# A change to a kernel

A Trainium2 kernel in raw Bass. Each change is traced through the code before it is run; then its result is given, and at the end why.

## The inputs

From the reference program:

~~~python
D_MODEL = 1024
BATCH = 1
SEQ = 128
DEPTH = 2
DEC_BATCH = 1
DEC_SEQ = 512
PAST_LEN = 128
GRID_W = 64
ATT_HEADS = 8
ATT_QK_DIM = 64
ATT_V_DIM = 2 * ATT_QK_DIM
ATT_QK_WIDTH = ATT_HEADS * 2 * ATT_QK_DIM
ATT_WIDTH = ATT_HEADS * ATT_V_DIM
ROPE_BASE = 10000.0
ROPE_AXIS_DIM = ATT_QK_DIM // 2
Q_BLOCK = 128
CONV_WIDTH = D_MODEL
CONV_K = 3
REC_HEADS = 8
REC_DK = 128
REC_DV = D_MODEL // REC_HEADS
REC_KW = REC_HEADS * REC_DK
REC_WIDTH = REC_HEADS * REC_DV
REC_CHUNK = 32
N_BRANCH = 3
PEER_HEADS = 8
PEER_N_KEYS = 128
PEER_N_EXPERTS = PEER_N_KEYS * PEER_N_KEYS
PEER_KEY_DIM = 256
PEER_HALF = PEER_KEY_DIM // 2
PEER_TOPK = 16
PEER_BLOCK = 128
LN_EPS = 1e-5
DEEPNORM_ALPHA = (2 * DEPTH) ** 0.25
DEEPNORM_BETA = (8 * DEPTH) ** -0.25
IN_SIZES = (ATT_QK_WIDTH, ATT_QK_WIDTH, ATT_WIDTH,
            CONV_WIDTH, CONV_WIDTH, CONV_WIDTH,
            REC_KW, REC_KW, REC_KW, REC_WIDTH, REC_WIDTH,
            N_BRANCH * D_MODEL)
W_IN_COLS = sum(IN_SIZES)
~~~

The reference program's inputs, by name, type and shape:

~~~text
x_prompt: float32 [1, 128, 1024]
x_sample: float32 [1, 512, 1024]
c: float32 [1, 1024]
cache_attn_k: float32 [1, 2, 128, 8, 128]
cache_attn_v: float32 [1, 2, 128, 8, 128]
state_hgrn: float32 [1, 2, 2, 8, 128, 128]
c_ctx: float32 [1024]
mod_w: float32 [2, 1024, 6144]
mod_b: float32 [2, 6144]
w_in: float32 [2, 1024, 14336]
attn_lambda: float32 [2, 4, 64]
attn_subln: float32 [2, 128]
conv_w: float32 [2, 3, 1024]
conv_b: float32 [2, 1024]
rec_lb: float32 [2, 2, 1024]
rec_norm: float32 [2, 128]
w_branch: float32 [2, 3, 1024, 1024]
w_out: float32 [2, 1024, 1024]
ln_g: float32 [2, 2, 1024]
ln_b: float32 [2, 2, 1024]
peer_wq: float32 [2, 1024, 2048]
peer_keys: float32 [2, 8, 2, 128, 128]
peer_u: float32 [2, 16384, 1024]
peer_v: float32 [2, 16384, 1024]
~~~

## The kernel

This version passes the check below. Parts that the changes do not touch are left out, as marked.

~~~python
import math
from contextlib import ExitStack, contextmanager
import numpy as np
import concourse.bass as bass
from concourse import mybir
F32 = mybir.dt.float32
F32R = mybir.dt.float32r
U32 = mybir.dt.uint32
ALU = mybir.AluOpType
ACT = mybir.ActivationFunctionType
AX = mybir.AxisListType
P = 128
D = 1024
KT = D // P
DEPTH = 2
LAT = 512
CTX = 128
TOK = LAT + CTX
NB = TOK // P
CHUNK = 512
HALF = CHUNK // 2
HEADS = 8
QK = 64
SCALE = QK ** -0.5
LEVELS = 7
EXPERTS = 128 * 128
PH = 8
TOPK = 16
# ... lines 29 to 31 left out
TINY = 2.0 ** -63
# ... lines 33 to 35 left out
ZQ, ZK, ZV, ZB, ZC, ZX, RQ, RFF, RFB, RI, RG, ZG = 0, 2, 4, 6, 8, 10, 12, 14, 16, 18, 20, 22
class Steps:
    def __init__(self, eng, sem, base=0):
        self.eng, self.sem, self.base, self.n = eng, sem, base, 0
    def mark(self, ins):
        self.n += 1
        ins.then_inc(self.sem, 1)
        return self.base + self.n
    def __call__(self, ins):
        self.eng.wait_ge(self.sem, self.mark(ins))
@contextmanager
def stage(nc, *names):
    with ExitStack() as ctx:
        sems = [ctx.enter_context(nc.semaphore(n)) for n in names]
        nums = sorted(s.num for s in sems)
        starts = [n for n in nums if n - 1 not in nums]
        ends = [n + 1 for n in nums if n + 1 not in nums]
        with nc.Block(no_gpsimd_drain=True) as block:
            yield block, sems
        for a, b in zip(starts, ends):
            nc.all_engine_barrier(sems_to_clear=range(a, b))
class Job:
    def __init__(self, weights, act_split, channel_major, engine, evac, after_on=None, after=None, after_all=False):
        self.weights, self.act_split, self.channel_major = weights, act_split, channel_major
        self.engine, self.evac, self.after_on, self.after, self.after_all = engine, evac, after_on, after, after_all
        self.tiles = HALF // P if channel_major else NB
class Turn:
    def __init__(self, rows, out_split, column, ident):
        self.rows, self.out_split, self.column, self.ident = rows, out_split, column, ident
        self.tiles = NB
class Beside:
    names = ()
    def load(self, sp):
        pass
    def prepare(self, pool):
# ... lines 71 to 77 stand in the diff
def bank_pair(ps):
    return ps[:].rearrange("p (b n) -> p b n", b=2)[:, :, 0:TOK // 2]
def token_pair(row):
    return row.rearrange("p (b n) -> p b n", b=2)
def low_part(nc, low, full, high):
    return nc.vector.tensor_tensor(low, full, high.bitcast(F32), ALU.subtract)
def projections(nc, name, jobs, ring, beside=None, then=None):
    beside = beside or Beside()
    weighted = [job for job in jobs if isinstance(job, Job)]
    runs = [(job, e) for job in jobs for e in ((0, 1) if isinstance(job, Job) else (None,))]
    half_of, n_halves = {}, 0
    for r, (job, e) in enumerate(runs):
        if e is not None:
            half_of[r], n_halves = n_halves, n_halves + 1
    tiles = [(r, m) for r, (job, e) in enumerate(runs) for m in range(job.tiles)]
# ... lines 93 to 95 left out
    with ExitStack() as ctx:
# ... lines 97 to 99 left out
        with stage(nc, f"{name}_w0", f"{name}_w1", f"{name}_tile", f"{name}_free0", f"{name}_free1",
                   f"{name}_free2", f"{name}_free3", f"{name}_dve", f"{name}_act", f"{name}_high", f"{name}_low",
                   f"{name}_pool", f"{name}_turned",
                   f"{name}_next", *[f"{name}_{n}" for n in beside.names]) as (block, sems):
            w_loaded, tile_done, slot_free = sems[0:2], sems[2], sems[3:7]
            dve_steps, act_steps, high_done, low_done, pool_steps, turn_high = sems[7:13]
            next_in, beside.S = sems[13], sems[14:]
# ... lines 107 to 121 left out
            def _(sp):
                beside.load(sp)
                for c, job in enumerate(weighted[1:], 1):
                    if c >= 2:
                        sp.wait_ge(low_done, splits(2 * (c - 2) + 1))
                    sp.dma_start(ring[c % 2][:], job.weights).then_inc(w_loaded[c % 2], 16)
                beside.finish(sp)
                if then is not None:
                    assert len(weighted) % 2 == 0
                    sp.wait_ge(low_done, splits(2 * (len(weighted) - 2) + 1))
                    sp.dma_start(ring[0][:], then).then_inc(next_in, 16)
                    sp.wait_ge(next_in, 16)
            @block.tensor
            def _(pe):
                for t, (r, m) in enumerate(tiles):
                    job, ps = runs[r][0], psum[t % 4]
                    if isinstance(job, Turn):
                        pe.wait_ge(slot_free[t % 4], t // 4)
                        pe.wait_ge(beside.ready, m + 1)
# ... lines 141 to 147 left out
                    if m == 0 and i > 0:
                        pe.wait_ge(low_done, splits(i))
# ... lines 150 to 153 left out
                    if job.channel_major:
                        w_cols = slice(m * P, (m + 1) * P)
                        spans = [(512 * b, slice(TOK // 2 * b, TOK // 2 * (b + 1))) for b in range(2)]
                    else:
                        w_cols = slice(0, HALF)
                        spans = [(0, slice(m * P, (m + 1) * P))]
                    for at, toks in spans:
                        for k in range(KT):
                            if t == 0 and at == 0:
                                for p, (k0, k1) in enumerate(pieces(0)):
                                    if k == k0:
                                        pe.wait_ge(low_done, p + 1)
# ... lines 166 to 184 left out
            def _(act):
                def split(i):
                    for p, (k0, k1) in enumerate(pieces(i)):
                        if i >= 2:
                            act.wait_ge(w_loaded[i // 2 % 2], 16 * ((i // 2 + 1) // 2))
                        act.activation(w_high[i % 2][:, k0:k1, :], raw(i)[:, k0:k1, :], ACT.Copy).then_inc(high_done, 1)
# ... lines 191 to 196 stand in the diff
                            act.wait_ge(tile_done, t + 1)
                            act.activation(job.out_split[0][:, :, b * P:(b + 1) * P], eight(psum[t % 4]), ACT.Copy,
                                           scale=job.column).then_inc(turn_high, 1)
                        continue
                    for t, m in tiles_of(r):
# ... lines 202 to 209 left out
            def _(dve):
                def split(i):
                    for p, (k0, k1) in enumerate(pieces(i)):
                        dve.wait_ge(high_done, splits(i) if i else p + 1)
                        low_part(nc, w_low[i % 2][:, k0:k1, :], raw(i)[:, k0:k1, :], w_high[i % 2][:, k0:k1, :]).then_inc(low_done, 1)
# ... lines 215 to 218 left out
                for r, (job, e) in enumerate(runs):
# ... lines 220 to 226 left out
                    for t, m in tiles_of(r):
                        if job.engine == "vector":
                            dve.wait_ge(tile_done, t + 1)
                            empty(dve, job, e, t, m, steps).then_inc(slot_free[t % 4], 1)
                        elif job.after_on == "vector":
                            dve.wait_ge(slot_free[t % 4], t // 4 + 1)
                            job.after(steps, m, e)
# ... lines 234 to 239 stand in the diff
                step = Steps(pool, pool_steps)
                for t, (r, m) in enumerate(tiles):
                    job, e = runs[r]
# ... lines 243 to 248 stand in the diff
    def __init__(self, nc, ctx, name):
        self.nc = nc
        self.cond = ctx.enter_context(nc.sbuf_tensor(f"{name}_cond", [P, KT, 2], F32))
        self.csilu = ctx.enter_context(nc.sbuf_tensor(f"{name}_csilu", [P, KT, 32], F32))
        self.rows = ctx.enter_context(nc.sbuf_tensor(f"{name}_bias", [P, MOD_CHUNKS, P], F32))
        self.psum = ctx.enter_context(nc.psum_tensor(f"{name}_ps", [P, MOD_CHUNKS * P], F32))
# ... lines 255 to 258 left out
    def load_small(self, sp, T, l, zeroed, small_in):
        sp.wait_ge(zeroed, 2)
# ... lines 261 to 272 left out
    def clear(self, pool, zeroed):
        self.nc.gpsimd.memset(self.rows[:], 0.0).then_inc(zeroed, 1)
        self.nc.gpsimd.memset(self.csilu[:], 0.0).then_inc(zeroed, 1)
    def add_bias(self, summed):
        for j in range(3):
            bank = self.rows[:, 4 * j:4 * j + 4, :].rearrange("p a n -> p (a n)")
            self.nc.vector.tensor_tensor(bank, self.psum[:, 512 * j:512 * (j + 1)], bank, ALU.add).then_inc(summed, 1)
# ... lines 280 to 286 left out
def modulation(nc, l, T, ring):
    with ExitStack() as ctx:
# ... lines 289 to 291 left out
        with stage(nc, *[f"mod_w{i}" for i in range(n)], "mod_zero", "mod_in", "mod_silu", "mod_tile", "mod_sum", "mod_out") as (block, sems):
            w_loaded, (zeroed, small_in, silu_done, tile_done, summed, rows_out) = sems[0:n], sems[n:]
# ... lines 294 to 321 left out
def modulate_and_transpose(nc, l, T, x_src, h_split, ident, first_part, ring):
    high, low = h_split
    with ExitStack() as ctx:
# ... lines 325 to 327 left out
        with stage(nc, "mt_x", "mt_vec_in", "mt_dve", "mt_tp", "mt_high", "mt_low", "mt_first") as (
# ... lines 329 to 339 left out
            def _(dve):
# ... lines 341 to 344 left out
                for b in range(NB + 1):
# ... lines 346 to 349 left out
                    if b > 0:
                        dve.wait_ge(high_done, b)
# ... lines 352 to 368 left out
def merge_jobs(nc, l, T, branch, h_split, branch_split, sig, merged_t, merged_split=None):
    first = branch == 2
# ... lines 371 to 392 left out
def w_in(T, l, c):
    return T["w_in"][bass.ds(l, 1), c].rearrange("a p k n -> (a p) k n")
class ConvBeside(Beside):
    names = ("taps", "pads")
    def __init__(self, nc, taps, weights, u):
        self.nc, self.taps, self.weights, self.u = nc, taps, weights, u
# ... lines 399 to 406 left out
def conv_branch(nc, l, T, h_split, u, y, merged_t, ring):
    with ExitStack() as ctx:
        cw = ctx.enter_context(nc.sbuf_tensor("conv_w_sb", [P, KT, 4], F32))
        out_split = [ctx.enter_context(nc.sbuf_tensor(f"conv_out_{part}", [P, KT, TOK], F32R)) for part in ("high", "low")]
        beside = ConvBeside(nc, cw, T["conv"][bass.ds(l, 1)].rearrange("a p k n -> (a p) k n"), u)
# ... lines 412 to 447 left out
def attention(nc, l, T, h_split, o_tok, v_tok, ring, ident):
    with ExitStack() as ctx:
        def sb(name, shape):
            return ctx.enter_context(nc.sbuf_tensor(name, shape, F32))
        q_t, k_t = sb("att_q", [P, HEADS, TOK]), sb("att_k", [P, HEADS, TOK])
# ... lines 453 to 465 left out
def attention_core(nc, l, T, q_t, k_t, v_tok, o_tok, ring, ident):
    BLOCKS, KEYS = NB, LAT + CTX
    UNITS = HEADS * BLOCKS
    with ExitStack() as ctx:
        def sb(name, shape):
            return ctx.enter_context(nc.sbuf_tensor(name, shape, F32))
# ... lines 472 to 495 left out
        with stage(nc, "ac_in", "ac_lam", "ac_lexp", "ac_rot", "ac_rotused", "ac_rope", "ac_staged", "ac_score", "ac_bias",
# ... lines 497 to 500 left out
            def _(sp):
                one = bass.ds(l, 1)
# ... lines 503 to 512 left out
            def _(pe):
# ... lines 514 to 517 left out
                def scores(n):
# ... lines 519 to 522 left out
                    for m in range(2):
                        if n:
                            pe.wait_ge(exped, 2 * (n - 1) + m + 1)
                        rows = slice(QK * m, QK * m + QK)
# ... lines 527 to 538 left out
                def values(n):
# ... lines 540 to 545 left out
                    blocks = [0, 1, 2, 3, NB] if u < BLOCKS - 1 else [NB - 1]
                    for b, vb in enumerate(blocks):
                        rows = v_old[:, h * P:(h + 1) * P] if vb == NB else v_tok[:, vb, h * P:(h + 1) * P]
# ... lines 549 to 581 left out
            def _(act):
                def exps(n):
                    w = width(n)
                    for m in range(2):
                        act.wait_ge(biased, 2 * n + m + 1)
                        act.activation(prob[n % 2][:, m, 0:w], ps_s[:, m, 0:w], ACT.Exp, bias=bias[:, n % 2, m:m + 1], scale=-1.0,
                                       accum_out=rs[:, n % 2, m:m + 1]).then_inc(exped, 1)
                def take(n):
# ... lines 590 to 593 left out
                    act.activation(prob_t[n % 2][:, 0:w], ps_t[:, 0:w], ACT.Copy).then_inc(pt_ready, 1)
# ... lines 595 to 602 left out
            def _(dve):
# ... lines 604 to 612 left out
                def mix(n):
                    w, inv, pr = width(n), ri[:, n % 2, :], prob[n % 2]
                    dve.wait_ge(exped, 2 * n + 2)
# ... lines 616 to 619 left out
                    V.scalar_tensor_tensor(pr[:, 0, 0:w], pr[:, 1, 0:w], ratio[:, n % 2:n % 2 + 1], pr[:, 0, 0:w], ALU.mult, ALU.add).then_inc(mixed, 1)
                def store(n):
# ... lines 622 to 625 left out
                    V.tensor_scalar(o_tok[:, u, h * P:(h + 1) * P], ps_o[:, 0:P], ri[:, n % 2, 0:1], None, ALU.mult).then_inc(o_out, 1)
                dve.wait_ge(loaded, 16 * 7)
# ... lines 628 to 630 left out
                V.tensor_reduce(lam[:, 0:2], lam_pr[:], AX.X, ALU.add).then_inc(lam_sum, 1)
# ... lines 632 to 645 left out
class NormBeside(Beside):
    names = ("column", "ms", "root", "ready")
    def __init__(self, nc, ctx, name, o_tok, scratch, weight, factor):
        def sb(n, shape):
            return ctx.enter_context(nc.sbuf_tensor(f"{name}_{n}", shape, F32))
        self.nc, self.o_tok, self.scratch, self.weight, self.factor = nc, o_tok, scratch, weight, factor
        self.column, self.fac = sb("column", [P, 1]), sb("fac", [P, 1])
        self.ms, self.rstd = sb("ms", [P, NB * HEADS]), sb("rstd", [P, NB * HEADS])
# ... lines 654 to 656 left out
    def load(self, sp):
        sp.dma_start(self.column[:], self.weight).then_inc(self.S[0], 16)
        if self.factor is not None:
            sp.dma_start(self.fac[:], self.factor).then_inc(self.S[0], 16)
    def vector_first(self, dve, step):
        V, ms_done, root_done = self.nc.vector, self.S[1], self.S[2]
# ... lines 663 to 665 left out
        V.tensor_scalar(self.ms[:], self.ms[:], 1.0 / P, EPS, ALU.mult, ALU.add).then_inc(ms_done, 1)
        dve.wait_ge(self.S[0], 16 if self.factor is None else 32)
# ... lines 668 to 674 left out
    def scalar_after_half(self, act, i):
        if i == 0:
            act.wait_ge(self.S[1], 1)
            act.activation(self.rstd[:], self.ms[:], ACT.Sqrt).then_inc(self.S[2], 1)
class AttentionBeside(NormBeside):
    def normalise(self, step):
        for b in range(NB):
# ... lines 682 to 696 stand in the diff
        def channel(c):
            def evac(eng, ps, m, step):
                return nc.scalar.activation(token_pair(q_t[:, 4 * c + m, :]), bank_pair(ps), ACT.Silu)
            return evac
        def token(c):
            def evac(eng, ps, m, step, half):
                return nc.vector.tensor_copy(i_tok[:, m, half_cols(c, half)], ps[:, 0:HALF])
# ... lines 704 to 710 stand in the diff
                    return evac
                def refine(c):
                    def after(step, m, half):
                        at = half_cols(c, half)
                        step(nc.gpsimd.tensor_tensor(kk[:, m, at], kk[:, m, at], lb[:, 1, at], ALU.mult))
                        step.mark(nc.gpsimd.tensor_tensor(kk[:, m, at], kk[:, m, at], lb[:, 0, at], ALU.add))
                    return after
                jobs = []
                if d == 0:
# ... lines 720 to 728 stand in the diff
        gate = merged_t[:].rearrange("p k t -> p (k t)").rearrange("p (b n) -> p b n", b=NB)
        beside = NormBeside(nc, ctx, "recm", o_tok, sig.rearrange("p k t -> p (k t)")[:, 0:D],
                            T["rec_norm"][bass.ds(l, 1), :].rearrange("a p -> p a"), None)
        def gated(c):
            def evac(eng, ps, m, step, half):
                return nc.scalar.activation(gate[:, m, half_cols(c, half)], ps[:, 0:HALF], ACT.Silu)
            return evac
        def times_gate(c):
            def after(step, m, half):
# ... lines 738 to 742 left out
                if h == HEADS - 1:
                    last.then_inc(beside.ready, 1)
            return after
        jobs = [Job(w_in(T, l, RG + c), h_split, False, "scalar", gated(c), "vector", times_gate(c)) for c in range(2)]
# ... lines 747 to 749 left out
class MixerEnd(AttentionBeside):
# ... lines 751 to 754 left out
        self.ring, self.mod_rows, self.output = ring, mod_rows, output
    def finish(self, sp):
# ... lines 757 to 763 left out
        for i in range(2):
            sp.wait_ge(self.low_done, self.split_of(self.output + i))
            sp.dma_start(self.ring[i][:], self.mod_rows(i)).then_inc(done, 16)
        sp.wait_ge(done, 16 * (NB + 2))
def attention_out(nc, l, T, h_split, o_tok, sig, merged_t, y_tok, x_tok, rows, ring, ident):
    with ExitStack() as ctx:
        branch_split = [ctx.enter_context(nc.sbuf_tensor(f"att_out_{part}", [P, KT, TOK], F32R)) for part in ("high", "low")]
        scratch = sig[:, KT // 2:, :].rearrange("p k t -> p (k t)")[:, 0:D]
        beside = MixerEnd(nc, ctx, "attm", o_tok, scratch, T["subln"][bass.ds(l, 1), :].rearrange("a p -> p a"),
# ... lines 773 to 776 left out
        def evac(c):
            def f(eng, ps, m, step, half):
                cols = half_cols(c, half)
                if c == 0 and half == 0 and m == 0:
                    eng.wait_ge(beside.S[4], 32)
# ... lines 782 to 788 left out
def prepare(nc, T, ident):
    with ExitStack() as ctx:
        def sb(name, shape):
            return ctx.enter_context(nc.sbuf_tensor(name, shape, F32))
        lb_in, rows = sb("lb_in", [2, DEPTH, D]), sb("lb_out", [2, DEPTH, 2, D])
        top, total, sel = sb("lb_top", [2, 1, D]), sb("lb_total", [2, D]), sb("lb_sel", [2, DEPTH])
        with stage(nc, "pre_in", "pre_lb", "pre_exp", "pre_dve", "pre_rows", "pre_out") as (
                block, (copied, lb_loaded, exped, dve_steps, rows_done, lb_out)):
            @block.sync
            def _(sp):
                sp.dma_start(lb_in[:], T["rec_lb"].rearrange("j d n -> d j n")).then_inc(lb_loaded, 16)
                sp.dma_start(sel[:], T["sel"][0:2, :]).then_inc(lb_loaded, 16)
                for dst, src in ((T["y_sample"], T["x_sample"]), (T["y_prompt"], T["x_prompt"]), (ident[:], T["ident"])):
                    sp.dma_start(dst, src).then_inc(copied, 16)
                sp.wait_ge(rows_done, 1)
                sp.dma_start(T["lb_rows"].rearrange("d l a n -> d (l a n)"), rows[:].rearrange("p l a n -> p (l a n)")).then_inc(lb_out, 16)
                sp.wait_ge(lb_out, 16)
                sp.wait_ge(copied, 48)
            @block.scalar
            def _(act):
                act.wait_ge(dve_steps, 2)
                act.activation(lb_in[:], lb_in[:], ACT.Exp).then_inc(exped, 1)
            @block.vector
            def _(dve):
# ... lines 813 to 816 left out
                dve.wait_ge(exped, 1)
                step(nc.vector.tensor_tensor(total[:], lb_in[:, 0, :], lb_in[:, 1, :], ALU.add))
                step(nc.vector.reciprocal(total[:], total[:]))
                step(nc.vector.tensor_tensor(total[:], lb_in[:, 1, :], total[:], ALU.mult))
                for j in range(DEPTH):
# ... lines 822 to 828 stand in the diff
    UNITS, GROUPS = NB * HEADS, NB * HEADS // G
    SUB, COMPS = 32, 6
    CW = COMPS * SUB
    XW = LEVELS + 1
    LAST = LEVELS * P
    PAIRS, GP, BLOCK_PAIRS = UNITS // 2, G // 2, HEADS // 2
    OFF = 512
    CTX_BLOCK = NB - 1
    edge = P - 1 if d == 0 else 0
    upper, lower = (1, 0) if d == 0 else (0, 1)
# ... lines 839 to 853 stand in the diff
        weights = [sb(f"w{j}", [P, 2 * P]) for j in range(2)]
        decay = sb("decay", [P, 8])
        ps_d = [ctx.enter_context(nc.psum_tensor(f"scan{d}_ps_d{j}", [P, 1024], F32)) for j in range(2)]
        ps_a = ctx.enter_context(nc.psum_tensor(f"scan{d}_ps_a", [P, 1024], F32))
        ps_o = [ctx.enter_context(nc.psum_tensor(f"scan{d}_ps_o{j}", [P, 512], F32)) for j in range(2)]
        def cols(t, h, n=1):
            return t[:, h * P:(h + n) * P]
        def where(n):
            return blocks[n // HEADS], n % HEADS
        def heads(q):
            b, h = where(2 * q)
            return b, slice(h * P, (h + 2) * P)
# ... lines 866 to 900 stand in the diff
                        nc.tensor.matmul(ps[:, 0:W], suffix[:], lfp[g % 2][:], start=m == 0, stop=m == 1)
                    for h in range(G):
                        last = nc.tensor.transpose(ps[:, 512 + h * P:512 + (h + 1) * P], cols(group(kk, g), h), ident[:])
                    last.then_inc(spans, 1)
                def span_sums(n):
                    x, g = span_item(n), n // G
                    if x >= 2:
                        pe.wait_ge(exped, x - 1)
                    for c in (0, 512):
                        for m, lfp in enumerate((lf_high, lf_low)):
                            last = nc.tensor.matmul(ps_d[x % 2][:, c:c + 512], cols(lfp[g % 2], n % G), levels[:, c:c + 512], start=m == 0, stop=m == 1)
                    last.then_inc(spans, 1)
# ... lines 913 to 919 stand in the diff
                    pe.wait_ge(x_done, q + 1)
                    if q:
                        pe.wait_ge(w_done, q)
                    for j in range(2):
                        b, h = where(2 * q + j)
# ... lines 925 to 935 left out
                        for s in range(P // SUB):
                            near(COMPS - 1, k_tr[g % 3], hg * P + s * SUB, q_t[:, h, :], b * P + s * SUB, s)
                        for s in (lower, 2 + lower):
                            far(s - lower + upper, SUB, 5, s)
                        for s in (2 * lower, 2 * lower + 1):
                            last = far(2 * upper, 2 * SUB, 6, s)
# ... lines 942 to 947 stand in the diff
                    if q >= 2:
                        pe.wait_ge(s_done, q - 1)
                    if q >= BLOCK_PAIRS:
                        pe.wait_ge(s_done, q - BLOCK_PAIRS + 1)
                    for j in range(2):
                        b, h = where(2 * q + j)
                        o, s = cols(ps_o[q % 2], j), cols(ps_o[q % 2], 2 + j)
                        values = cols(i_tok[:, b, :], h)
                        latent = b != CTX_BLOCK
                        nc.tensor.matmul(o, cols(weights[q % 2], j), values, start=True, stop=not latent)
                        if latent:
# ... lines 959 to 970 stand in the diff
                        outputs(q - 1)
                    ahead(2 * q + 4)
                    ahead(2 * q + 5)
# ... lines 974 to 991 stand in the diff
                def rests(g):
                    x = turn_item(g)
                    act.wait_ge(spans, x + 1)
                    if g >= 3:
                        act.wait_ge(o_done, GP * (g - 2))
# ... lines 997 to 1020 stand in the diff
                    act.wait_ge(spans, x + 1)
                    if n >= 4:
                        act.wait_ge(a_done, n // 2 - 1)
# ... lines 1024 to 1062 stand in the diff
                    return sides[q // GP % 2][:, at:at + 2 * XW * P].rearrange("p (j x) -> p j x", j=2)
                def times(q):
                    x = xs[q % 2]
                    dve.wait_ge(exped, span_item(2 * q + 1) + 1)
                    dve.wait_ge(sides_done, q // GP + 1)
                    V.tensor_tensor(x[:, :, 0:LAST], x[:, :, 0:LAST], side_of(q)[:, :, 0:LAST], ALU.mult).then_inc(x_done, 1)
# ... lines 1069 to 1074 left out
                def assemble(q):
# ... lines 1076 to 1078 left out
                    step(V.tensor_reduce(summed[:].rearrange("p j c -> p (j c)"), part[:].rearrange("p (c a) -> p c a", a=COMPS), AX.X, ALU.add))
                    full = [P, 2, P // SUB, SUB]
                    step(V.tensor_tensor(spread, summed[:].unsqueeze(2).to_broadcast(full), bmask[:].unsqueeze(1).to_broadcast(full), ALU.mult))
                    if q >= 2:
                        dve.wait_ge(o_done, q - 1)
# ... lines 1084 to 1089 stand in the diff
                    if d == 0:
                        V.tensor_copy(o, ps_o[q % 2][:, 0:2 * P])
                    else:
                        V.tensor_tensor(o, o, ps_o[q % 2][:, 0:2 * P], ALU.add)
                    if b == CTX_BLOCK:
                        V.tensor_copy(state_ctx[:, at], s).then_inc(s_done, 1)
                        return
                    for j in range(2):
                        mine = state[:, at.start + j * P:at.start + (j + 1) * P]
# ... lines 1099 to 1109 stand in the diff
                    if q + 1 < PAIRS:
                        times(q + 1)
                    if q % GP == 0 and g + 1 < GROUPS:
                        decayed(g + 1)
                    if q % GP == 0 and g + 2 < GROUPS:
# ... lines 1115 to 1121 left out
def first_norm(nc, l, T, y_tok, x_tok, gb, early, h_tok, h_split, x_to, ring, ident):
    high, low = h_split
    after = bass.ds(l + 1, 1)
    with ExitStack() as ctx:
        def sb(n, shape):
            return ctx.enter_context(nc.sbuf_tensor(f"ln1_{n}", shape, F32))
# ... lines 1128 to 1132 left out
        with stage(nc, "ln1_w0", "ln1_w1", "ln1_w2", "ln1_w3", "ln1_vec", "ln1_dve", "ln1_var", "ln1_rt", "ln1_xd", "ln1_hd", "ln1_out",
                   "ln1_tp", "ln1_high", "ln1_low", "ln1_zero", "ln1_small", "ln1_silu", "ln1_tile", "ln1_sum", "ln1_rows") as (block, sems):
            w_loaded = sems[0:4]
            vec_in, dve_steps, var_done, root_done, x_done, h_done, stored, transposed, high_done, low_done = sems[4:14]
            zeroed, small_in, silu_done, tile_done, summed, rows_out = sems[14:]
            @block.sync
            def _(sp):
# ... lines 1140 to 1142 left out
                for j, row in enumerate(("ln_g", "ln_b")):
                    sp.dma_start(gb[:, j, :], T[row][bass.ds(l, 1), 0, :].to_broadcast([P, D])).then_inc(vec_in, 16)
# ... lines 1145 to 1154 left out
            def _(pe):
# ... lines 1156 to 1159 left out
                def turn(b):
                    pe.wait_ge(h_done, b + 1)
                    if b >= 2:
                        pe.wait_ge(low_done, b - 1)
# ... lines 1164 to 1175 left out
            def _(act):
# ... lines 1177 to 1179 left out
                for b in range(NB):
# ... lines 1181 to 1183 left out
                    act.activation(high[:, :, b * P:(b + 1) * P], psum[b % 2][:].rearrange("p (k t) -> p k t", k=KT),
                                   ACT.Copy).then_inc(high_done, 1)
                act.wait_ge(stored, 16 * NB)
            @block.vector
            def _(dve):
                step = Steps(dve, dve_steps)
                V = nc.vector
                def low_of(b):
                    cols = slice(b * P, (b + 1) * P)
                    dve.wait_ge(high_done, b + 1)
                    low_part(nc, low[:, :, cols], psum[b % 2][:].rearrange("p (k t) -> p k t", k=KT), high[:, :, cols]).then_inc(low_done, 1)
# ... lines 1195 to 1200 left out
                V.tensor_scalar(mv[:, :, 1], mv[:, :, 1], EPS, None, ALU.add).then_inc(var_done, 1)
# ... lines 1202 to 1205 left out
                for b in range(NB):
                    x, h, cond = x_tok[:, b, :], h_tok[:, b, :], b // (NB - 1)
                    step(V.scalar_tensor_tensor(x, x, mv[:, b, 0:1], gb[:, 0, :], ALU.subtract, ALU.mult))
                    V.scalar_tensor_tensor(x, x, root[:, b:b + 1], gb[:, 1, :], ALU.mult, ALU.add).then_inc(x_done, 1)
# ... lines 1210 to 1217 left out
def experts(nc, l, T, h_split, h_tok, y_tok, early, small, ident, u_in, v_in, ring, x_from, x_to, w_next):
    units = NB * PH
    with ExitStack() as ctx:
        def sb(name, shape, dt=F32):
            return ctx.enter_context(nc.sbuf_tensor(name, shape, dt))
# ... lines 1223 to 1230 left out
        raw, keys = carve(0, KT, HALF), carve(0, 2 * PH, P)
        q_t = [carve(0, 2, 2 * P) for _ in range(2)]
# ... lines 1233 to 1236 left out
        index = [sb(f"ex_index{j}", [P, TOPK], U32) for j in range(4)]
# ... lines 1238 to 1265 left out
        with stage(nc, "ex_in", "ex_wraw", "ex_high", "ex_low", "ex_asked", "ex_turned", "ex_scored", "ex_udone", "ex_vdone", "ex_gelu",
# ... lines 1267 to 1330 left out
            def _(dve):
# ... lines 1332 to 1372 left out
                def low(h):
                    dve.wait_ge(high_done, h + 1)
                    low_part(nc, w_low[h % 2][:], raw, w_high[h % 2][:]).then_inc(low_done, 1)
# ... lines 1376 to 1563 left out
def trunk(nc, T, depth=DEPTH, stop=None):
    with ExitStack() as ctx:
        def sb(name, shape, dt=F32):
            return ctx.enter_context(nc.sbuf_tensor(name, shape, dt))
        ident = sb("ident", [P, P])
# ... lines 1569 to 1571 left out
        ring = [sb(f"ring{i}", [P, KT, CHUNK]) for i in range(2)]
# ... lines 1573 to 1582 left out
        def rows(b):
# ... lines 1584 to 1600 left out
def constants():
    eye = np.eye(P, dtype=np.float32)
    levels = np.zeros((2, P, LEVELS + 1, P), np.float32)
    mask = np.zeros((2, P, LEVELS + 1, P), np.float32)
    s, t = np.meshgrid(np.arange(P), np.arange(P), indexing="ij")
    for a in range(LEVELS):
        half = 1 << a
# ... lines 1608 to 1612 left out
    suffix = np.stack([s > t, s < t]).astype(np.float32)
    levels[1], mask[1] = levels[0, ::-1, :, ::-1], mask[0, ::-1, :, ::-1]
    cmask = np.zeros((2, P, 6, 32), np.float32)
# ... lines 1616 to 1618 left out
    cmask = cmask.transpose(0, 1, 3, 2)
    bmask = (s // 32 == t // 32).astype(np.float32)
    half, quarter = QK // 2, QK // 4
# ... lines 1622 to 1682 left out
~~~

## The check

Each version is built for the chip and then run in the instruction-level simulator with its race detector on. The run must end, and the outputs must be finite and agree with the reference within bounds. A version can fail by a data race, a semaphore race, a deadlock, NaN or inf, wrong values, a read of memory that it has not written, or a refusal by the build. The simulator fills memory that was never written with NaN and refuses most reads of bytes that still belong to an earlier tile.

## Change 1, to the kernel above

~~~diff
--- before.py
+++ after.py
@@ -71,7 +71,13 @@
         pass
     def vector_first(self, dve, step):
         pass
+    def scalar_first(self, act):
+        pass
     def scalar_after_half(self, act, i):
+        pass
+    def vector_last(self, dve):
+        pass
+    def pool_after_tile(self, pool, step, t):
         pass
     def finish(self, sp):
         pass
@@ -191,6 +197,7 @@
                 steps = Steps(act, act_steps)
                 split(0)
                 split(1)
+                beside.scalar_first(act)
                 for r, (job, e) in enumerate(runs):
                     if isinstance(job, Turn):
                         for t, b in tiles_of(r):
@@ -234,6 +241,7 @@
                     if half_of[r] + 2 < n_halves:
                         dve.wait_ge(tile_done, done_through[r])
                         split(half_of[r] + 2)
+                beside.vector_last(dve)
             @block.gpsimd
             def _(pool):
                 beside.prepare(pool)
@@ -243,6 +251,7 @@
                     if isinstance(job, Job) and job.after_on == "gpsimd":
                         pool.wait_ge(slot_free[t % 4], t // 4 + 1)
                         job.after(step, m, e)
+                    beside.pool_after_tile(pool, step, t)
 MOD_CHUNKS = 6 * D // CHUNK
 MOD_GROUPS = 4
 class Modulation:
@@ -682,15 +691,55 @@
             o = self.o_tok[:, b, :].rearrange("p (h v) -> p h v", h=HEADS)
             self.nc.vector.tensor_tensor(o, o, self.rstd[:, b * HEADS:(b + 1) * HEADS].unsqueeze(2).to_broadcast([P, HEADS, P]),
                                          ALU.mult).then_inc(self.ready, 1)
+class ScanHead:
+    def __init__(self, ctx, nc, d):
+        def sb(name, shape, dt=F32):
+            return ctx.enter_context(nc.sbuf_tensor(f"scan{d}_{name}", shape, dt))
+        self.levels, self.suffix = sb("levels", [P, (LEVELS + 1) * P], F32R), sb("suffix", [P, P], F32R)
+        self.cmask, self.bmask = sb("cmask", [P, 192]), sb("bmask", [P, 4, 32])
+        self.lf = sb("lf", [P, D // 2])
+        self.lf_high, self.lf_low = sb("lfh0", [P, D // 2], F32R), sb("lfl0", [P, D // 2], F32R)
 class BoundsBeside(Beside):
-    names = ("bounds",)
-    def __init__(self, lb, rows):
-        self.lb, self.rows = lb, rows
+    names = ("bounds", "consts", "clamped", "logs", "loghigh", "rest")
+    def __init__(self, nc, T, d, lb, rows, kk, block, head, halves):
+        self.nc, self.T, self.d, self.lb, self.rows, self.kk, self.head = nc, T, d, lb, rows, kk, head
+        self.first, self.n_halves = kk[:, block, 0:D // 2], halves
+        self.spare = [kk[:, b, D // 2:D] for b in (0, 1, 2)]
     def load(self, sp):
+        T, d, head = self.T, self.d, self.head
         for j in range(2):
             sp.dma_start(self.lb[:, j, :], self.rows(j)).then_inc(self.S[0], 16)
+        levels = T["levels"][d].rearrange("p a t -> p (a t)")
+        for j in range(2):
+            sp.dma_start(self.spare[j], levels[:, j * (D // 2):(j + 1) * (D // 2)]).then_inc(self.S[1], 16)
+        sp.dma_start(self.spare[2][:, 0:P], T["suffix"][d]).then_inc(self.S[1], 16)
+        sp.dma_start(head.cmask[:], T["cmask"][d]).then_inc(self.S[1], 16)
+        sp.dma_start(head.bmask[:], T["bmask"]).then_inc(self.S[1], 16)
     def prepare(self, pool):
         pool.wait_ge(self.S[0], 32)
+    def scalar_first(self, act):
+        act.wait_ge(self.S[1], 16 * 5)
+        for j in range(2):
+            act.activation(self.head.levels[:, j * (D // 2):(j + 1) * (D // 2)], self.spare[j], ACT.Copy)
+        act.activation(self.head.suffix[:], self.spare[2][:, 0:P], ACT.Copy)
+    def pool_after_tile(self, pool, step, t):
+        if t != self.first_ready:
+            return
+        pool.wait_ge(step.sem, step.n)
+        self.nc.gpsimd.tensor_scalar(self.head.lf[:], self.first, TINY, None, ALU.max).then_inc(self.S[2], 1)
+        pool.wait_ge(self.S[2], 1)
+        self.nc.gpsimd.tensor_scalar(self.first, self.first, -1.0, 1.0, ALU.mult, ALU.add).then_inc(self.S[5], 1)
+    def scalar_after_half(self, act, i):
+        if i != self.n_halves - 2:
+            return
+        lf = self.head.lf
+        act.wait_ge(self.S[2], 1)
+        act.activation(lf[:], lf[:], ACT.Ln).then_inc(self.S[3], 1)
+        act.wait_ge(self.S[3], 1)
+        act.activation(self.head.lf_high[:], lf[:], ACT.Copy).then_inc(self.S[4], 1)
+    def vector_last(self, dve):
+        dve.wait_ge(self.S[4], 1)
+        low_part(self.nc, self.head.lf_low[:], self.head.lf[:], self.head.lf_high[:])
 def recurrent_branch(nc, l, T, h_split, q_t, o_tok, kk, ring, ident):
     with ExitStack() as ctx:
         i_tok = ctx.enter_context(nc.sbuf_tensor("rec_i", [P, NB, D], F32))
@@ -704,7 +753,9 @@
             return evac
         for d, first in enumerate((RFF, RFB)):
             with ExitStack() as bounds:
-                lb = bounds.enter_context(nc.sbuf_tensor(f"rec_bounds{d}", [P, 2, D], F32))
+                head = ScanHead(bounds, nc, d)
+                loop = bounds.enter_context(ExitStack())
+                lb = loop.enter_context(nc.sbuf_tensor(f"rec_bounds{d}", [P, 2, D], F32))
                 def sig(c):
                     def evac(eng, ps, m, step, half):
                         return nc.scalar.activation(kk[:, m, half_cols(c, half)], ps[:, 0:HALF], ACT.Sigmoid)
@@ -720,9 +771,12 @@
                     jobs += [Job(w_in(T, l, RQ + c), h_split, True, "scalar", channel(c)) for c in range(2)]
                     jobs += [Job(w_in(T, l, RI + c), h_split, False, "vector", token(c)) for c in range(2)]
                 jobs += [Job(w_in(T, l, first + c), h_split, False, "scalar", sig(c), "gpsimd", refine(c)) for c in range(2)]
-                projections(nc, f"rf{d}", jobs, ring,
-                            BoundsBeside(lb, lambda j: T["lb_rows"][d, bass.ds(l, 1), j, :].to_broadcast([P, D])))
-            scan(nc, l, T, d, q_t, i_tok, kk, o_tok, ring, ident, w_in(T, l, (RFB, RG)[d]))
+                beside = BoundsBeside(nc, T, d, lb, lambda j: T["lb_rows"][d, bass.ds(l, 1), j, :].to_broadcast([P, D]),
+                                      kk, 0 if d == 0 else NB - 1, head, 2 * len(jobs))
+                beside.first_ready = sum(2 * job.tiles for job in jobs[:-1]) - 1
+                projections(nc, f"rf{d}", jobs, ring, beside)
+                loop.close()
+                scan(nc, l, T, d, q_t, i_tok, kk, o_tok, ring, ident, w_in(T, l, (RFB, RG)[d]), head)
 def recurrent_out(nc, l, T, h_split, o_tok, sig, merged_t, ring, ident):
     with ExitStack() as ctx:
         branch_split = [ctx.enter_context(nc.sbuf_tensor(f"rec_out_{part}", [P, KT, TOK], F32R)) for part in ("high", "low")]
@@ -822,7 +876,7 @@
                     step(nc.vector.tensor_scalar(rows[:, j, 0, :], total[:], sel[:, j:j + 1], None, ALU.mult))
                     last = nc.vector.tensor_scalar(rows[:, j, 1, :], rows[:, j, 0, :], -1.0, 1.0, ALU.mult, ALU.add)
                 last.then_inc(rows_done, 1)
-def scan(nc, l, T, d, q_t, i_tok, kk, o_tok, ring, ident, then):
+def scan(nc, l, T, d, q_t, i_tok, kk, o_tok, ring, ident, then, head):
     blocks = list(range(NB)) if d == 0 else list(range(NB - 1, -1, -1))
     G = HEADS // 2
     W = G * P
@@ -839,15 +893,13 @@
     with ExitStack() as ctx:
         def sb(name, shape, dt=F32):
             return ctx.enter_context(nc.sbuf_tensor(f"scan{d}_{name}", shape, dt))
-        levels, suffix = sb("levels", [P, XW * P], F32R), sb("suffix", [P, P], F32R)
-        cmask, bmask = sb("cmask", [P, CW]), sb("bmask", [P, P // SUB, SUB])
+        levels, suffix, cmask, bmask, lf = head.levels, head.suffix, head.cmask, head.bmask, head.lf
         state = sb("state", [P, D])
         state_ctx = kk[:, 0 if d == 0 else CTX_BLOCK, :]
         sides = [r[:].rearrange("p k n -> p (k n)") for r in ring]
         xs = [sb(f"x{j}", [P, 2, XW * P]) for j in range(2)]
         carried = [sb(f"carried{j}", [P, 2, P]) for j in range(2)]
-        lf = sb("lf", [P, W])
-        lf_high, lf_low = ([sb(f"{n}{j}", [P, W], F32R) for j in range(2)] for n in ("lfh", "lfl"))
+        lf_high, lf_low = ([first, sb(f"{n}1", [P, W], F32R)] for n, first in (("lfh", head.lf_high), ("lfl", head.lf_low)))
         k_dec, k_tr = ([sb(f"{n}{j}", [P, W]) for j in range(3)] for n in ("kdec", "ktr"))
         part, summed = sb("part", [P, 2 * CW]), sb("summed", [P, 2, SUB])
         spread = part[:, 0:2 * P].rearrange("p (j s c) -> p j s c", j=2, c=SUB)
@@ -866,35 +918,48 @@
         def group(t, g):
             return t[:, blocks[g // 2], (g % 2) * W:(g % 2 + 1) * W]
         def span_item(n):
-            return 1 + n + min((n + G - 1) // G, GROUPS - 1)
+            return 1 + n + min((n + G - 2) // G, GROUPS - 1)
         def turn_item(g):
-            return span_item(G * (g - 1)) + 1 if g else 0
-        with stage(nc, "sc_in", "sc_cast", "sc_gate", "sc_ln", "sc_high", "sc_low", "sc_span", "sc_exped", "sc_turned", "sc_kdec",
+            return span_item(G * (g - 1) + 1) + 1 if g else 0
+        SIDES = 2 * LEVELS + 1
+        def side_parts(g, i):
+            view = sides[g % 2].rearrange("p (h a t) -> p h a t", h=G, a=XW)
+            keys = k_tr[g % 3][:].rearrange("p (h t) -> p h t", h=G)
+            queries = q_t[:, (g % 2) * G:(g % 2 + 1) * G, blocks[g // 2] * P:(blocks[g // 2] + 1) * P]
+            if i == 2 * LEVELS:
+                return view[:, :, LEVELS, :], queries
+            a, half = i % LEVELS, (lower, upper)[i // LEVELS]
+            def halves(t):
+                return t.rearrange("p h (blk two sub) -> p h blk two sub", two=2, sub=1 << a)[:, :, :, half, :]
+            return halves(view[:, :, a, :]), halves(keys if i < LEVELS else queries)
+        with stage(nc, "sc_in", "sc_gate", "sc_ln", "sc_high", "sc_low", "sc_span", "sc_exped", "sc_turned", "sc_kdec",
                    "sc_side", "sc_x", "sc_zero", "sc_a", "sc_w", "sc_o", "sc_state", "sc_dve", "sc_out",
                    "sc_rest", "sc_carried") as (block, sems):
-            (loaded, cast, gate_ready, ln_done, high_done, low_done, spans, exped, turned, kdec_done,
+            (loaded, gate_ready, ln_done, high_done, low_done, spans, exped, turned, kdec_done,
              sides_done, x_done, zeroed, a_done, w_done, o_done, s_done, dve_steps, s_out, rest_ready, carry_ready) = sems
             @block.sync
             def _(sp):
                 one = bass.ds(l, 1)
-                sp.dma_start(xs[0][:, 0, :], T["levels"][d].rearrange("p a t -> p (a t)")).then_inc(loaded, 16)
-                sp.dma_start(xs[1][:, 0, 0:P], T["suffix"][d]).then_inc(loaded, 16)
-                sp.dma_start(cmask[:], T["cmask"][d]).then_inc(loaded, 16)
-                sp.dma_start(bmask[:], T["bmask"]).then_inc(loaded, 16)
                 sp.dma_start(state[:], T["state"][one, d].rearrange("a p n -> (a p) n")).then_inc(loaded, 16)
-                sp.wait_ge(s_done, (blocks.index(CTX_BLOCK) + 1) * BLOCK_PAIRS)
-                sp.dma_start(T["new_state"][one, d].rearrange("a p n -> (a p) n"), state_ctx).then_inc(s_out, 16)
+                def new_state():
+                    sp.wait_ge(s_done, (blocks.index(CTX_BLOCK) + 1) * BLOCK_PAIRS)
+                    sp.dma_start(T["new_state"][one, d].rearrange("a p n -> (a p) n"), state_ctx).then_inc(s_out, 16)
+                if blocks[0] == CTX_BLOCK:
+                    new_state()
                 sp.wait_ge(x_done, PAIRS - GP)
                 sp.wait_ge(carry_ready, PAIRS - GP)
                 sp.dma_start(ring[0][:], then).then_inc(s_out, 16)
+                if blocks[0] != CTX_BLOCK:
+                    new_state()
                 sp.wait_ge(s_out, 32)
             @block.tensor
             def _(pe):
                 def turn(g):
                     x = turn_item(g)
                     ps = ps_d[x % 2]
-                    pe.wait_ge(low_done, g + 1)
-                    pe.wait_ge(rest_ready, g + 1)
+                    if g:
+                        pe.wait_ge(low_done, g)
+                        pe.wait_ge(rest_ready, g)
                     if x >= 2:
                         pe.wait_ge(exped, x - 1)
                     for m, lfp in enumerate((lf_high, lf_low)):
@@ -913,7 +978,7 @@
                 def ahead(n):
                     if n < UNITS:
                         span_sums(n)
-                        if n % G == 0 and n // G + 1 < GROUPS:
+                        if n % G == 1 and n // G + 1 < GROUPS:
                             turn(n // G + 1)
                 def pairs(q):
                     g = q // GP
@@ -942,6 +1007,8 @@
                     last.then_inc(a_done, 1)
                 def outputs(q):
                     g = q // GP
+                    if q == 0:
+                        pe.wait_ge(loaded, 16)
                     pe.wait_ge(w_done, q + 1)
                     pe.wait_ge(kdec_done, g + 1)
                     pe.wait_ge(carry_ready, q + 1)
@@ -959,12 +1026,10 @@
                             nc.tensor.matmul(o, carried[q % 2][:, j, :], cols(state, h), start=False, stop=True)
                         last = nc.tensor.matmul(s, cols(k_dec[g % 3], h % G), values, start=True, stop=True)
                     last.then_inc(o_done, 1)
-                pe.wait_ge(loaded, 16 * 5)
-                pe.wait_ge(zeroed, 1)
-                pe.wait_ge(cast, 2)
                 turn(0)
                 for n in range(4):
                     ahead(n)
+                pe.wait_ge(zeroed, 1)
                 for q in range(PAIRS):
                     pairs(q)
                     if q:
@@ -974,18 +1039,18 @@
                 outputs(PAIRS - 1)
             @block.gpsimd
             def _(pool):
-                for g in range(GROUPS):
-                    if g:
-                        pool.wait_ge(low_done, g)
+                for g in range(1, GROUPS):
+                    if g >= 2:
+                        pool.wait_ge(low_done, g - 1)
                     nc.gpsimd.tensor_scalar(lf[:], group(kk, g), TINY, None, ALU.max).then_inc(gate_ready, 1)
-                    pool.wait_ge(gate_ready, g + 1)
+                    pool.wait_ge(gate_ready, g)
                     nc.gpsimd.tensor_scalar(group(kk, g), group(kk, g), -1.0, 1.0, ALU.mult, ALU.add).then_inc(rest_ready, 1)
             @block.scalar
             def _(act):
                 def logs(g):
-                    act.wait_ge(gate_ready, g + 1)
+                    act.wait_ge(gate_ready, g)
                     act.activation(lf[:], lf[:], ACT.Ln).then_inc(ln_done, 1)
-                    act.wait_ge(ln_done, g + 1)
+                    act.wait_ge(ln_done, g)
                     if g >= 2:
                         act.wait_ge(spans, span_item(G * (g - 1) - 1) + 1)
                     act.activation(lf_high[g % 2][:], lf[:], ACT.Copy).then_inc(high_done, 1)
@@ -997,24 +1062,14 @@
                     act.activation(k_dec[g % 3][:], ps_d[x % 2][:, 0:W], ACT.Exp).then_inc(turned, 1)
                     act.activation(k_tr[g % 3][:], ps_d[x % 2][:, 512:], ACT.Copy).then_inc(exped, 1)
                 def side(g, first, last):
-                    view = sides[g % 2].rearrange("p (h a t) -> p h a t", h=G, a=XW)
-                    keys = k_tr[g % 3][:].rearrange("p (h t) -> p h t", h=G)
-                    queries = q_t[:, (g % 2) * G:(g % 2 + 1) * G, blocks[g // 2] * P:(blocks[g // 2] + 1) * P]
                     if first == 0:
                         act.wait_ge(exped, turn_item(g) + 1)
                         if g >= 2:
                             act.wait_ge(x_done, GP * (g - 1))
                             act.wait_ge(carry_ready, GP * (g - 1))
                     for i in range(first, last):
-                        if i == 2 * LEVELS:
-                            out, src = view[:, :, LEVELS, :], queries
-                        else:
-                            a, half = i % LEVELS, (lower, upper)[i // LEVELS]
-                            def halves(t):
-                                return t.rearrange("p h (blk two sub) -> p h blk two sub", two=2, sub=1 << a)[:, :, :, half, :]
-                            out, src = halves(view[:, :, a, :]), halves(keys if i < LEVELS else queries)
-                        copied = act.activation(out, src, ACT.Copy)
-                    if last == 2 * LEVELS + 1:
+                        copied = act.activation(*side_parts(g, i), ACT.Copy)
+                    if last == SIDES:
                         copied.then_inc(sides_done, 1)
                 def exps(n):
                     x = span_item(n)
@@ -1024,39 +1079,36 @@
                         act.wait_ge(carry_ready, n // 2 - 1)
                     act.activation(xs[n // 2 % 2][:, n % 2, :], ps_d[x % 2][:], ACT.Exp).then_inc(exped, 1)
                 nc.scalar.preload_act_table_set("natural_log_exp_and_others")
-                act.wait_ge(loaded, 16 * 5)
-                act.activation(levels[:], xs[0][:, 0, :], ACT.Copy).then_inc(cast, 1)
-                act.activation(suffix[:], xs[1][:, 0, 0:P], ACT.Copy).then_inc(cast, 1)
-                act.wait_ge(cast, 2)
-                logs(0)
-                logs(1)
                 rests(0)
-                side(0, 0, 2 * LEVELS + 1)
                 for n in range(UNITS):
                     g = n // G
                     exps(n)
+                    if n == 0:
+                        side(0, 0, LEVELS - 1)
+                        act.activation(*side_parts(0, LEVELS - 1), ACT.Copy).then_inc(sides_done, 1)
+                    if n == 1:
+                        logs(1)
                     if g + 1 < GROUPS:
-                        if n % G == 0:
+                        if n % G == 1:
                             rests(g + 1)
-                            side(g + 1, 0, 2)
-                        elif n % G == 1:
-                            side(g + 1, 2, 7)
+                            side(g + 1, 0, 5)
                         elif n % G == 2:
-                            side(g + 1, 7, 11)
+                            side(g + 1, 5, 9)
                             if g + 2 < GROUPS:
                                 logs(g + 2)
-                        else:
-                            side(g + 1, 11, 15)
+                        elif n % G == 3:
+                            side(g + 1, 9, SIDES)
             @block.vector
             def _(dve):
                 step = Steps(dve, dve_steps)
                 V = nc.vector
                 def low(g):
-                    dve.wait_ge(high_done, g + 1)
+                    dve.wait_ge(high_done, g)
                     low_part(nc, lf_low[g % 2][:], lf[:], lf_high[g % 2][:]).then_inc(low_done, 1)
                 def decayed(g):
                     dve.wait_ge(turned, g + 1)
-                    dve.wait_ge(rest_ready, g + 1)
+                    if g:
+                        dve.wait_ge(rest_ready, g)
                     V.tensor_tensor(k_dec[g % 3][:], k_dec[g % 3][:], group(kk, g), ALU.mult).then_inc(kdec_done, 1)
                 def side_of(q):
                     at = q % GP * 2 * XW * P
@@ -1084,6 +1136,8 @@
                     V.tensor_tensor(weights[q % 2][:], part[:, 0:2 * P], ps_a[:, OFF:OFF + 2 * P], ALU.add).then_inc(w_done, 1)
                 def carry(q):
                     b, at = heads(q)
+                    if q == 0:
+                        dve.wait_ge(loaded, 16)
                     s = ps_o[q % 2][:, 2 * P:]
                     dve.wait_ge(o_done, q + 1)
                     o = o_tok[:, b, at]
@@ -1099,11 +1153,11 @@
                         last = V.scalar_tensor_tensor(mine, mine, decay[:, q % 4 * 2 + j:q % 4 * 2 + j + 1], s[:, j * P:(j + 1) * P], ALU.mult, ALU.add)
                     last.then_inc(s_done, 1)
                 V.memset(ps_a[:, OFF:OFF + 2 * P], 0.0).then_inc(zeroed, 1)
-                low(0)
+                for i in range(LEVELS, SIDES):
+                    step(V.tensor_copy(*side_parts(0, i)))
+                decayed(0)
+                times(0)
                 low(1)
-                decayed(0)
-                dve.wait_ge(loaded, 16 * 5)
-                times(0)
                 carrying(0)
                 for q in range(PAIRS):
                     g = q // GP
~~~

### Trace

Step 1. Hunks in order.
- Beside gains `scalar_first`, `vector_last` and `pool_after_tile`; projections calls them on ACT, DVE and Pool.
- New `ScanHead` holds levels, suffix, cmask, bmask, lf and the first lf_high/lf_low.
- `BoundsBeside` has six semaphores. It stages constants in `kk[:, 0..2, 512:1024]`, casts them and computes group 0's gate logs.
- `recurrent_branch` allocates head, then lb in an inner stack that closes before scan.
- `scan` takes head and drops `cast`. Turns shift from `n % G == 0` to `== 1`, and the gate counts shift by one.
- The prefetch into ring[0] may precede the new_state store.
- Group 0's side copies are split between ACT and DVE.

Step 2. Space. The head adds 4096+512+768+512+2048+2048+2048 = 12032 bytes during projections. The scan's own total does not change, since the same tensors only move. Its remaining tensors are state 4096, xs 16384, carried 2048, lfh1/lfl1 4096, k_dec/k_tr 12288, part and summed 1792, weights 2048 and decay 32, together 42784. Projections beside the head has lb 8192 and the split weights; lines 97 to 99 are left out. Four `[P, 8, 256]` F32 pieces would be 32768, giving 40960, still below 42784. That size is inferred, so the total is not formed exactly. `loop.close()` frees lb above head, in stack order.

Step 3. Constants. Five DMAs increment S[1] by 16, and `act.wait_ge(self.S[1], 16 * 5)` takes the full sum. Each levels half is 512 columns and each spare is 512 wide. Is the spare overwritten before the casts read it? The only other writers of columns 512 up are `sig(1)` on ACT and then Pool's refine. ACT is strict FIFO by the Trainium skill's ScalarE queue rule. Moreover `sig(1)` waits for a matmul that needs a later split's low_done, which needs a high_done issued after `scalar_first`. So the path is ordered by semaphores too. For d=1, the store of `kk[:, 0, :]` from the previous scan ended at `sp.wait_ge(s_out, 32)`.

Step 4. `first_ready`. For d=0: RQ has 2 tiles per half, so 8 over both jobs; RI gives 20; the first gate job gives 10. That is 38 - 1 = 37, the last tile of c=0, half 1. For d=1 it is 9. At that point `pool.wait_ge(step.sem, step.n)` waits for value 20, since ten refines give two marks each. All of `kk[:, block, 0:512]` is refined, for block 0 or block 4, matching group 0 of either direction. The clamp into lf increments S[2], Pool waits for it, and only then is the source complemented in place. Later refines touch columns 512 up only.

Step 5. ACT at half `n_halves - 2`: index 10 of 12, or 2 of 4. By then ACT has emptied tile 37, so Pool can reach S[2] without needing anything later from ACT. Ln, wait S[3], Copy to lf_high, S[4]; DVE then forms lf_low at its end. Would `scalar_after_half` be called for an index with `i + 2 == n_halves`? Lines 202 to 209 are left out. If the call sat inside a guard like DVE's `half_of[r] + 2 < n_halves`, S[4] would never come. The printed lines do not show that, and NormBeside's use at i=0 does not decide it. It stays an open risk.

Step 6. Stage boundary. Scan's `turn(0)` reads suffix, lf_high[0], lf_low[0] and group 0 of kk without waits. The writers are ACT, DVE and Pool in the previous stage, closed by the Block's end and `all_engine_barrier`. `no_gpsimd_drain=True` raises the question of Pool's complement, whose S[5] nobody waits on. Five tiles per half for two halves follow it on Pool, each with a `step(...)` that waits for a later Pool instruction, through tile 47. Each core takes its share in order, so a later completion on all eight cores covers the earlier complement. That closes without relying on a drain.

Step 7. Item numbers. PE order is turn0, n0, n1, turn1, n2, n3, n4, n5, turn2. `span_item`: n=0→1, 1→2, 2→1+2+1=4, 3→5, 4→6, 5→7, 6→9. `turn_item(1)=3`, `turn_item(2)=8`. At the end, turn9 follows n=33: `span_item(33)=1+33+8=42`, turn 43, n=34→44, and n=39→1+39+9=49. ACT's order is rests0, exps0, exps1, rests1, exps2, the same sequence, so `exped >= x-1` frees the right ps_d.

Step 8. Startup for deadlock. turn0 and n0 need nothing. n1 needs exped 1 from rests(0). turn1 needs low_done 1, rest_ready 1, exped 2. ACT: rests0, exps0, seven key copies with sides_done 1, exps1 (spans 3 reached), logs(1) with gate_ready 1 from Pool's g=1. DVE: eight copies, decayed(0) on turned 1, times(0) on exped 3 and sides_done 1, then low(1) on high_done 1. All precede turn1, and rests(1) follows it. No cycle.

Step 9. Next trip. ACT at n=2 runs logs(2): gate_ready 2 needs low_done 1; spans 6 needs item 5, which needs exped 4 from rests(1). Both are met. PE runs pairs(0), n4, n5, then turn2, which needs low_done 2 and exped 7. DVE at q=0 begins with times(1) on exped 6 and decayed(1) on turned 2. The block under `g + 2 < GROUPS` is left out, presumably low(2), before any carry. exps(4) needs a_done 1 and carry_ready 1, both before turn2. Then, after rests(2), `side(2, 0, 5)` waits x_done 2 and carry_ready 2, later than the old n=4 point.

Step 10. Middle and last. With g=4, logs(6) at n=18 waits for the span of n=19, which needs only rests(5), issued at n=17. rests(5) needs o_done 6, whose outputs(5) precedes n=16 on PE. At g=8, rests(9) runs at n=33 and no logs follow; g=9 has neither. Pool writes lf for g only after low(g-1); logs(g) overwrites lf_high[g%2] only after the last span of g-2. The shifted counts agree.

Step 11. Side split. `side_parts(0, i)` for i=7..14 reads q_t only and writes upper halves and row 7; ACT writes lower halves of rows 0..6. The bytes are disjoint. DVE waits on its own copies through `step`, and ACT's copies through sides_done. `tensor_copy` takes SBUF F32 on both sides with three free dims, which is legal.

Step 12. Other waits. `loaded` now carries one DMA; `outputs(0)` and `carry(0)` wait 16 before state is read or changed. ps_a is guarded by `pe.wait_ge(zeroed, 1)` before pairs. Names and unpacked semaphores are 20 each. ring[0] is refilled after x_done 18 and carry_ready 18, when group 8 is finished and group 9 uses ring[1]. Both DMAs still meet s_out 32.

Step 13. No fault follows from the printed lines. The riskiest new access is `turn(0)` reading group 0 of kk and the head without waits, closed by the barrier in `stage` and Pool's later steps. The residual risk is the unseen call site of `scalar_after_half`. The forecast is that the version passes.

Verdict before the run: it passes the check (chance of passing: 83 in 100).

### Result

The version passed the check. It also gave the right result on a Trainium2 chip.

## Why change 1 passed

A near version failed with a data race:

~~~text
RaceCondition: Single-core race (core 0)
READ(ring0) without proper synchronization with prior op WRITE(ring0) which is Activation instruction #95, but this READ is only synchronized with Activation instructions through #87.
Prior Instruction I-4279 : ACT Activation out=[dt.float32@ring0_set+260:[[4096, 128], [1024, 4], [8, 16], [1, 4]]] in=[dt.float32@main_set+132:[[5120, 128], [640, 4], [8, 16], [1, 4]], 0, 1, 0] func=ActivationFunctionType.Copy 
[cut]
~~~

From that version to this one:

~~~diff
--- before.py
+++ after.py
@@ -1097,5 +1097,5 @@
                             if g + 2 < GROUPS:
                                 logs(g + 2)
-                        else:
+                        elif n % G == 3:
                             side(g + 1, 9, SIDES)
             @block.vector
~~~

The sides are easiest to break: `sides[g % 2]` reuses one ring buffer every second group, and only the call with `first == 0` waits, `x_done` and `carry_ready` at `GP * (g - 1)`. Later slices rely on that call having gone first on ACT.

Here the first slice moved to `n % G == 1`, so `n % G == 0` must copy nothing for group g+1. `elif n % G == 3:` ensures that; a bare `else` also catches 0.

The near version's message fits n = 4. Offset 260 is level 2 (256) plus 4, and the query offset 132 is block 1 plus 4: slice i = 9 of group 2, written into ring0 with no wait. On ACT, exps(3) is followed by six copies of `side(1, 9, SIDES)`, then exps(4), then this copy: 87 + 8 = 95. times(1) waits for `exped` 6, which is exps(3). The cut message does not name the reader; likely it is times(1), still reading group 0 from ring0.

The stray calls also raise `sides_done` early. In the passing version, side(2, 0, 5) runs at n = 5 after `x_done` 2 and `carry_ready` 2. The old kernel's `else` was safe because its branches took 0, 1 and 2. The rule comes from the code; the message shows the breach.

The trace in hindsight. Steps 7 to 10 decided it: the shifted items and waits recount correctly, and step 9 placed side(2, 0, 5) behind `x_done` 2 and `carry_ready` 2. No step tested which branch takes `n % G == 0` in the sides chain, the place where the near version broke. Step 2's split-weight size, step 5's call site of `scalar_after_half` and step 9's "presumably low(2)" rested on left-out lines. The pass settles the doubts of steps 2 and 5: the build found space, and the logs are computed without a hang.

To carry over. When a software-pipelined schedule moves its first, waiting slice to another residue, run every residue through the branch chain, and check that a closing `else` cannot reach a later slice before the slice that waits for the buffer.
